# A change to a kernel

A Trainium2 kernel in Tile for eight cores. Each change is traced through the code before it is run; then its result is given, and at the end why.

## The inputs

From the reference program:

~~~python
D_MODEL = 1024
BATCH = 1
SEQ = 512
DEPTH = 1
CHUNK = 64
PLE_DIM = 256
HEAD_DIM = 64
SWA_HEADS = 8
SWA_KV_HEADS = 2
SWA_GROUP = SWA_HEADS // SWA_KV_HEADS
WINDOW = 128
SWA_BLOCK = WINDOW
FOX_HEADS = 8
FOX_BLOCK = 128
D_FF = 4 * D_MODEL
N_BRANCH = 2
RMS_EPS = 1e-6
SWA_Q = SWA_HEADS * HEAD_DIM
SWA_KV = SWA_KV_HEADS * HEAD_DIM
FOX_W = FOX_HEADS * HEAD_DIM
GATE_W = N_BRANCH * D_MODEL
SPLIT_POINTS = tuple(np.cumsum([SWA_Q, SWA_KV, SWA_KV, FOX_W, FOX_W, FOX_W, FOX_HEADS]).tolist())
D_IN = SPLIT_POINTS[-1] + GATE_W
kernel_name = "hybrid_swa_sink_fox_gated_block"
_drawn_inputs = setup_float32
def setup_float32(seed: int = 0) -> dict:
    key = jax.random.key(0)
    ks = jax.random.split(key, 18)
    def dense(k, fan_in, fan_out):
        return jax.random.normal(k, (DEPTH, fan_in, fan_out), jnp.float32) * fan_in ** -0.5
    def gain(k, shape):
        return 1.0 + 0.02 * jax.random.normal(k, shape, jnp.float32)
    return {
        "x": jax.random.normal(ks[0], (BATCH, SEQ, D_MODEL), jnp.float32),
        "p": jax.random.normal(ks[1], (DEPTH, BATCH, SEQ, PLE_DIM), jnp.float32),
        "g_mix": gain(ks[2], (DEPTH, D_MODEL)),
        "w_in": dense(ks[3], D_MODEL, D_IN),
        "b_forget": 3.0 + 0.5 * jax.random.normal(ks[4], (DEPTH, FOX_HEADS), jnp.float32),
        "swa_sinks": 0.5 * jax.random.normal(ks[5], (DEPTH, SWA_HEADS), jnp.float32),
        "w_br_swa": dense(ks[6], SWA_Q, D_MODEL),
        "w_br_fox": dense(ks[7], FOX_W, D_MODEL),
        "w_mix_out": dense(ks[8], D_MODEL, D_MODEL),
        "g_mlp": gain(ks[9], (DEPTH, D_MODEL)),
        "w_ff1": dense(ks[10], D_MODEL, D_FF),
        "w_ff2": dense(ks[11], D_FF, D_MODEL),
        "g_ple": gain(ks[12], (DEPTH, D_MODEL)),
        "w_ple_gate": dense(ks[13], D_MODEL, D_MODEL),
        "w_ple_proj": dense(ks[14], PLE_DIM, D_MODEL),
        "g_final": gain(ks[15], (D_MODEL,)),
    }
def setup_float32(seed=0):
    import zlib
    import numpy as np
    out = dict(_drawn_inputs(seed))
    spreads = {}
    factors = {'g_mix': 7.913,
     'swa_sinks': 8.0,
     'g_mlp': 9.432,
     'g_ple': 200.0,
     'g_final': 23.847,
     'p': 8.0,
     'w_ple_gate': 8.0,
     'w_ple_proj': 8.0}
    for name, (base, spread) in spreads.items():
        noise = np.random.default_rng([zlib.crc32(name.encode()), seed]).standard_normal(out[name].shape)
        drawn = base * np.exp(spread * noise) if base else spread * noise
        out[name] = __import__('jax').numpy.asarray(drawn.astype(out[name].dtype))
    for name, factor in factors.items():
        out[name] = (out[name] * factor).astype(out[name].dtype)
    return out
def setup_inputs():
    return {k: jnp.asarray(v).astype(jnp.bfloat16) for k, v in setup_float32(0).items()}
~~~

## The kernel

This version passes the check below.

~~~python
import concourse.bass as bass
from concourse import mybir
from concourse.masks import make_identity
BF = mybir.dt.bfloat16
F16 = mybir.dt.float16
F32 = mybir.dt.float32
AF = mybir.ActivationFunctionType
ALU = mybir.AluOpType
AX = mybir.AxisListType
ET = mybir.EngineType
ALL8 = ("core_a", "core_b", "hbm")
GROUPS = [list(range(8))]
EPS = 1e-6
NEG = -1e30
LNEXP = "natural_log_exp_and_others"
SIGM = "sigmoid_and_others"
def input_shard_spec():
    return {
        "p": (None, None, ALL8, None),
        "x": (None, ALL8, None),
        "b_forget": (None, ALL8),
        "swa_sinks": (None, ALL8),
        "w_ff1": (None, None, ALL8),
        "w_ff2": (None, ALL8, None),
    }
def kernel(tc, ins, outs):
    nc = tc.nc
    with (
        tc.sbuf_pool(name="sb", bufs=1) as sb,
        tc.sbuf_pool(name="wk", bufs=3) as wk,
        tc.psum_pool(name="ps", bufs=1) as pp,
        tc.manual_schedule(engines={ET.PE, ET.Activation, ET.DVE, ET.SP}),
    ):
        body(tc, nc, ins, outs[0], sb, wk, pp)
def body(tc, nc, ins, out, sb, wk, pp):
    V, S, G, T, D = nc.vector, nc.scalar, nc.gpsimd, nc.tensor, nc.sync
    def psA(name, dt=F32, shape=(128, 512)):
        return pp.tile(list(shape), dt, name=name, tag="A", bufs=4)
    def psB(name, dt=F32, shape=(128, 512)):
        return pp.tile(list(shape), dt, name=name, tag="B", bufs=2)
    def psC(name, dt=F32, shape=(128, 512)):
        return pp.tile(list(shape), dt, name=name, tag="C", bufs=2)
    def after(later, earlier):
        tc.add_manual_dep(later.ins, earlier.ins.name,
                          mybir.DependencyInfo(mybir.DependencyClass.Sync, mybir.DependencyReason.DATA),
                          reason="order of loads")
        return later
    S.preload_act_table_set(LNEXP)
    xo = sb.tile([64, 1024], BF, name="xo")
    S.dma_start(out=xo[:], in_=ins["x"][0])
    graw = sb.tile([8, 4, 128], BF, name="graw")
    gnames = ("g_mix", "g_mlp", "g_ple", "g_final")
    def load_g(i):
        src = ins[gnames[i]][:] if i == 3 else ins[gnames[i]][0]
        return (S if i == 0 else D).dma_start(out=graw[:, i, :], in_=src.rearrange("(k p) -> k p", p=128))
    load_g(0)
    bfo = sb.tile([128, 1], BF, name="bfo")
    S.dma_start(out=bfo[:], in_=ins["b_forget"][:, :].to_broadcast([128, 1]))
    wbr = sb.tile([128, 8, 1024], BF, name="wbr", tag="big16")
    def load_br(h):
        D.dma_start(out=wbr[0:64, h:h + 2, :], in_=ins["w_br_swa"][0, h * 64:(h + 2) * 64].rearrange("(h d) n -> d h n", d=64))
        D.dma_start(out=wbr[64:128, h:h + 2, :], in_=ins["w_br_fox"][0, h * 64:(h + 2) * 64].rearrange("(h d) n -> d h n", d=64))
    pid = D.partition_id()
    QA, QB, LA, LB, KH, KL, KB = (sb.tile([128, 512], F16, name=nm) for nm in ("QA", "QB", "LA", "LB", "KH", "KL", "KB"))
    sph = sb.tile([128, 4, 128], F16, name="sph")
    vz = sb.tile([128, 4, 3, 64], F16, name="vz")
    sinkc = sb.tile([128, 1], BF, name="sinkc")
    G.memset(sinkc[:], 0.0)
    w_in = ins["w_in"][0].rearrange("(k p) n -> p k n", p=128)
    wq = sb.tile([128, 8, 128], BF, name="wq")
    wkk = sb.tile([128, 8, 128], BF, name="wkk")
    wv = sb.tile([128, 8, 128], BF, name="wv")
    wf = sb.tile([128, 8, 1], BF, name="wf")
    wg = sb.tile([128, 8, 256], BF, name="wg")
    kv = (pid // 4) * 64
    D.dma_start(out=wq[:, :, 0:64], in_=w_in[:, :, bass.ds(pid * 64, 64)])
    D.dma_start(out=wq[:, :, 64:128], in_=w_in[:, :, bass.ds(pid * 64 + 768, 64)])
    D.dma_start(out=wkk[:, :, 0:64], in_=w_in[:, :, bass.ds(kv + 512, 64)])
    D.dma_start(out=wkk[:, :, 64:128], in_=w_in[:, :, bass.ds(pid * 64 + 1280, 64)])
    D.dma_start(out=wf[:], in_=w_in[:, :, bass.ds(pid + 2304, 1)])
    zero = sb.tile([128, 512], BF, name="zero")
    V.memset(zero[:], 0.0)
    slopes = sb.tile([128, 8], F32, name="slopes")
    for h in range(8):
        V.memset(slopes[:, h:h + 1], 2.0 ** (-(h + 1)))
    pid_s = S.partition_id()
    myslope = sb.tile([128, 1], F32, name="myslope")
    S.copy(myslope[:], slopes[:, bass.ds(pid_s, 1)])
    onesb = sb.tile([128, 128], BF, name="onesb")
    V.memset(onesb[:], 1.0)
    eps = sb.tile([128, 1], F32, name="eps")
    V.memset(eps[:], EPS)
    ramp = sb.tile([128, 32], BF, name="ramp")
    V.tensor_tensor_scan(ramp[:], onesb[:, 0:32], zero[:, 0:32], 0.0, op0=ALU.add, op1=ALU.add)
    rampT = sb.tile([128, 32], BF, name="rampT")
    V.transpose(rampT[:], ramp[:])
    idb = sb.tile([128, 128], BF, name="idb")
    V.memset(idb[:], 0.0)
    for i in range(4):
        r = slice(32 * i, 32 * i + 32)
        V.tensor_tensor(idb[r, r], ramp[r, :], rampT[r, :], op=ALU.is_equal)
    def warm(n, w=512):
        t = psB("warm")
        for _ in range(n):
            T.matmul(t[:, 0:w], zero[:, 0:128], zero[:, 0:w], start=True, stop=True)
    warm(4)
    xops = [psA("xops", BF, (128, 4, 64)) for _ in range(2)]
    for k in range(8):
        T.transpose(xops[k // 4][:, k % 4, :], xo[:, k * 128:(k + 1) * 128], idb[0:64, 0:64])
    gps = psC("gps", BF, (128, 4, 8))
    gT = sb.tile([128, 32], F32, name="gT")
    T.transpose(gps[:, 0, :], graw[:, 0, :], idb[0:8, 0:8])
    V.tensor_copy(gT[:, 0:8], gps[:, 0, :])
    def gB(i, k0, k1, w=64):
        return gT[:, 8 * i + k0:8 * i + k1].unsqueeze(2).to_broadcast([128, k1 - k0, w])
    def rstd_tail(sp, nm):
        ln = sb.tile([128, 64], F32, name="ln" + nm)
        S.activation(ln[:], sp[:], AF.Ln, bias=eps[:], scale=1.0 / 1024)
        r = sb.tile([128, 64], F32, name="r" + nm)
        S.activation(r[:], ln[:], AF.Exp, scale=-0.5)
        return r
    def stat_mm(sp, sq, k0, k1):
        for k in range(k0, k1):
            T.matmul(sp[:], onesb[:], sq[:, k, :], start=k == 0, stop=k == 7)
    H = ((0, 4), (4, 8))
    PIECES = ((0, 2), (2, 4), (4, 8))
    def norm_mul(nm, hg, r):
        u = []
        for i, (a, b) in enumerate(PIECES):
            t = sb.tile([128, b - a, 64], F16, name=f"{nm}{i}")
            last = V.tensor_tensor(t[:], hg[:, a:b, :], r[:].unsqueeze(1).to_broadcast([128, b - a, 64]), op=ALU.mult)
            u.append(t)
        return u, last
    def gather_u(u, nm, tag):
        res = []
        for i, (a, b) in enumerate(PIECES):
            t = sb.tile([128, b - a, 8, 64], F16, name=f"{nm}{i}", tag=f"{tag}{i}")
            with tc.collective(replica_groups=GROUPS, shared_outs=[t[:]], sems=1, stream=f"{nm}{i}") as cc:
                (recv,) = cc.sems
                inc = cc.remote_dma_broadcast_einops(t[:], u[i][:], remote_sem=recv, repeat="R p k f -> S p k R f")
                cc.wait_inc(recv, inc, acquire=[t[:]])
            res += [t[:, k] for k in range(b - a)]
        return res
    sq1 = sb.tile([128, 8, 64], BF, name="sq1")
    xg = sb.tile([128, 8, 64], F32, name="xg")
    ssp1 = psC("ssp1", F32, (128, 64))
    for i, (a, b) in enumerate(H):
        S.activation(sq1[:, a:b], xops[i][:], AF.Square)
        V.tensor_tensor(xg[:, a:b], xops[i][:], gB(0, a, b), op=ALU.mult)
        if i == 0:
            warm(1, 128)
        stat_mm(ssp1, sq1, a, b)
    r1 = rstd_tail(ssp1, "1")
    u1, last_u1 = norm_mul("u1", xg, r1)
    warm(5)
    ua = gather_u(u1, "ua", "ug")
    def load_w(t, ap, k0, k1, dep=None):
        r = ap.rearrange("(k p) n -> p k n", p=128)
        i = D.dma_start(out=t[:, k0:k1, :], in_=r[:, k0:k1, :])
        if dep is not None:
            after(i, dep)
    after(D.dma_start(out=wv[:, :, 0:64], in_=w_in[:, :, bass.ds(kv + 640, 64)]), last_u1)
    D.dma_start(out=wv[:, :, 64:128], in_=w_in[:, :, bass.ds(pid * 64 + 1792, 64)])
    D.dma_start(out=sinkc[0:1, :], in_=ins["swa_sinks"][:, :])
    for i in range(2):
        D.dma_start(out=wg[:, i * 4:i * 4 + 4, :], in_=w_in[:, i * 4:i * 4 + 4, bass.ds(pid * 256 + 2312, 256)])
    for i in range(1, 4):
        load_g(i)
    po = sb.tile([64, 256], BF, name="po")
    D.dma_start(out=po[:], in_=ins["p"][0, 0])
    for h in range(0, 8, 2):
        load_br(h)
    wmix = sb.tile([128, 8, 1024], BF, name="wmix")
    for k in range(0, 4):
        load_w(wmix, ins["w_mix_out"][0], k, k + 1)
    tri = sb.tile([128, 512], F16, name="tri")
    G.memset(tri[:], 1.0)
    G.affine_select(out=tri[:], in_=tri[:], compare_op=ALU.is_ge, fill=0.0, base=0,
                    pattern=[[1, 512]], channel_multiplier=-1)
    cmask = sb.tile([128, 128], BF, name="cmask")
    G.memset(cmask[:], 0.0)
    G.affine_select(out=cmask[:], in_=cmask[:], compare_op=ALU.is_ge, fill=NEG, base=0,
                    pattern=[[-1, 128]], channel_multiplier=1)
    dist = sb.tile([128, 256], F32, name="dist")
    G.iota(dist[:], [[-1, 256]], base=128, channel_multiplier=1, allow_small_or_imprecise_dtypes=True)
    idh = sb.tile([128, 128], F16, name="idh")
    V.tensor_copy(idh[:], idb[:])
    dmask = sb.tile([128, 256], BF, name="dmask")
    V.scalar_tensor_tensor(dmask[:], dist[:], -1.0, dist[:], op0=ALU.mult, op1=ALU.min)
    V.memset(dmask[0:64, 192:256], NEG)
    V.memset(dmask[64:128, 0:64], NEG)
    dslope = sb.tile([128, 128], BF, name="dslope")
    V.tensor_scalar(dslope[:], idb[:], myslope[:], None, op0=ALU.mult)
    losel = sb.tile([64, 1], F32, name="losel")
    V.memset(losel[:], 0.0)
    V.memset(losel[0:2, :], -1.0)
    V.memset(losel[0:1, :], 0.0)
    V.memset(sph[:], 0.0)
    G.memset(QA[64:128, :], 0.0)
    G.memset(LA[64:128, :], 0.0)
    G.memset(LB[0:64, :], 0.0)
    G.memset(LB[0:3, :], 1.0)
    G.memset(QB[0:64, :], 0.0)
    G.memset(vz[:, :, 1, :], 0.0)
    qp = psA("qp")
    kp = psA("kp")
    def qk_mm(w, p, k0, k1):
        for k in range(k0, k1):
            T.matmul(p[:], w[:, k, :], ua[k], start=k == 0, stop=k == 7)
    def f_mm():
        for t in range(4):
            for k in range(8):
                T.matmul(fps[:, t:t + 1], ua[k][:, 2 * t:2 * t + 2, :], wf[:, k, :], start=k == 0, stop=k == 7)
    vps = []
    def v_mm(i):
        p = psB("vps", F32, (128, 2, 128))
        for t in range(2):
            for k in range(8):
                T.matmul(p[:, t, :], ua[k][:, 4 * i + 2 * t:4 * i + 2 * t + 2, :], wv[:, k, :], start=k == 0, stop=k == 7)
        vps.append(p)
    A_, B_, ALL = slice(0, 64), slice(64, 128), slice(0, 128)
    def hi_part(hi, p, r, sc=1.0):
        S.activation(hi[r, :], p[r, :], AF.Copy, scale=sc)
    def lo_part(lo, p, hi, r, sc=1.0):
        V.scalar_tensor_tensor(lo[r, :], p[r, :], sc, hi[r, :], op0=ALU.mult, op1=ALU.subtract)
    fps = psC("fps", F32, (128, 4))
    lf, na, sp = (sb.tile([128, 4], F32, name=nm) for nm in ("lf", "na", "sp"))
    def sp_in():
        V.tensor_scalar(lf[:], fps[:], bfo[:], None, op0=ALU.add)
        V.scalar_tensor_tensor(na[:], lf[:], -1.0, lf[:], op0=ALU.mult, op1=ALU.min)
    def sp_act():
        S.activation(na[:], na[:], AF.Exp)
        S.activation(na[:], na[:], AF.Ln, bias=1.0)
    def sp_hi():
        V.scalar_tensor_tensor(sp[:], lf[:], 0.0, na[:], op0=ALU.min, op1=ALU.subtract)
        V.tensor_scalar(sph[:, :, 0:2], sp[:].unsqueeze(2).to_broadcast([128, 4, 2]), -1.0, None, op0=ALU.mult)
        V.scalar_tensor_tensor(sph[:, :, 2], sp[:], -1.0, sph[:, :, 0], op0=ALU.mult, op1=ALU.subtract)
    def v_out(eng, i):
        (S.copy if eng is S else V.tensor_copy)(vz[:, 2 * i:2 * i + 2, 0:3:2, :],
                                                vps[i][:].rearrange("p t (h d) -> p t h d", h=2))
    cps = psC("cps")
    chi = sb.tile([64, 512], F16, name="chi")
    def dec_mm():
        for t in range(4):
            T.matmul(cps[:, t * 128:512], sph[:, t, :], tri[:, 0:512 - t * 128], start=t == 0, stop=t == 3)
    def c_hi():
        S.copy(chi[:], cps[0:64, :])
    def c_lo():
        V.scalar_tensor_tensor(KB[0:64, :], chi[:], losel[:], cps[0:64, :], op0=ALU.mult, op1=ALU.add)
    def kb_copy():
        G.tensor_copy(KB[64:128, :], KH[64:128, :])
    oT = psC("oT")
    oS = sb.tile([128, 512], F16, name="oS")
    gsend = sb.tile([128, 2, 512], F16, name="gsend")
    class Unit:
        def __init__(self, half, n):
            self.half, self.n = half, n
            self.kb0 = (n - 1 if n else 0) if half == 0 else 0
            self.nk = n + 1 - self.kb0
            self.w = self.nk * 128
        def scores(self):
            qs = slice(self.n * 128, (self.n + 1) * 128)
            ks = slice(self.kb0 * 128, (self.n + 1) * 128)
            w = self.w
            s = self.s = psA("s")
            if self.half == 0:
                T.matmul(s[:, 0:w], QA[:, qs], KH[:, ks], start=True, stop=False)
                T.matmul(s[:, 0:w], LA[:, qs], KH[:, ks], start=False, stop=False)
                T.matmul(s[:, 0:w], QA[:, qs], KL[:, ks], start=False, stop=False)
                T.matmul(s[:, 0:w], dslope[:], dmask[:, 256 - w:256], start=False, stop=True)
                T.matmul(s[:, w:w + 1], onesb[:], sinkc[:], start=True, stop=True)
                self.we = w + 1
            else:
                T.matmul(s[:, 0:w], QB[:, qs], KH[:, ks], start=True, stop=False)
                T.matmul(s[:, 0:w], QB[:, qs], KL[:, ks], start=False, stop=False)
                T.matmul(s[:, w - 128:w], idb[:], cmask[:], start=False, stop=False)
                T.matmul(s[:, 0:w], LB[:, qs], KB[:, ks], start=False, stop=True)
                self.we = w
        def rmax(self):
            self.nm = wk.tile([128, 1], F32, name="nm", bufs=6)
            V.tensor_reduce(self.nm[:], self.s[:, 0:self.we], axis=AX.X, op=ALU.max, negate=True)
        def exp(self):
            self.P = wk.tile([128, 513], F16, name="P", bufs=6)
            self.rs = wk.tile([128, 1], F32, name="rs", bufs=6)
            S.activation(self.P[:, 0:self.we], self.s[:, 0:self.we], AF.Exp, bias=self.nm[:], accum_out=self.rs[:])
        def diag(self):
            rc = wk.tile([128, 1], F32, name="rc", bufs=6)
            V.reciprocal(rc[:], self.rs[:])
            self.dr = wk.tile([128, 128], F16, name="dr", bufs=6)
            V.tensor_scalar(self.dr[:], idh[:], rc[:], None, op0=ALU.mult)
        def trans(self):
            self.pt = psB("pt")
            for j in range(self.nk):
                T.matmul(self.pt[:, j * 128:(j + 1) * 128], self.P[:, j * 128:(j + 1) * 128], self.dr[:], start=True, stop=True)
        def evac(self, eng):
            self.PT = wk.tile([128, 512], F16, name="PT", bufs=8)
            (S.copy if eng is S else V.tensor_copy)(self.PT[:, 0:self.w], self.pt[:, 0:self.w])
        def pv(self):
            h, n = self.half, self.n
            for j in range(self.nk):
                T.matmul(oT[:, n * 128:(n + 1) * 128], vz[:, self.kb0 + j, h:h + 2, :],
                         self.PT[:, j * 128:(j + 1) * 128], start=False, stop=False, skip_group_check=True)
    gall = sb.tile([128, 16, 64], F16, name="gall")
    def gate_act(b, gp):
        r = S.activation(gsend[:, b, :], gp[:], AF.Sigmoid)
        dst = gall[:].rearrange("p (r b) f -> p b r f", b=2)[:, b]
        with tc.collective(replica_groups=GROUPS, shared_outs=[gall[:]], sems=1, stream=f"g{b}") as cc:
            (recv,) = cc.sems
            inc = cc.remote_dma_broadcast_einops(dst, gsend[:, b, :], remote_sem=recv, rearrange="R p (S f) -> S p R f")
            cc.wait_inc(recv, inc, acquire=[dst])
        return r
    A = [Unit(0, n) for n in range(4)]
    B = [Unit(1, n) for n in range(4)]
    T.matmul(oT[:], zero[:, 0:128], zero[:], start=True, stop=False, skip_group_check=True)
    gp = [psC("gp0"), None]
    def gate_part(b, k0, k1):
        if gp[b] is None:
            gp[b] = psA("gp1")
        for k in range(k0, k1):
            T.matmul(gp[b][:], wg[:, k, b * 128:(b + 1) * 128], ua[k], start=k == 0, stop=k == 7)
    qk_mm(wkk, kp, 0, 2)
    qk_mm(wq, qp, 0, 2)
    qk_mm(wq, qp, 2, 4)
    qk_mm(wkk, kp, 2, 4)
    f_mm()
    qk_mm(wq, qp, 4, 8)
    sp_in()
    sp_act()
    sp_hi()
    qk_mm(wkk, kp, 4, 8)
    hi_part(QB, qp, B_, 0.125)
    hi_part(QA, qp, A_, 0.125)
    lo_part(LB, qp, QB, B_, 0.125)
    dec_mm()
    hi_part(KH, kp, ALL)
    lo_part(LA, qp, QA, A_, 0.125)
    v_mm(0)
    kb_copy()
    c_hi()
    lo_part(KL, kp, KH, ALL)
    c_lo()
    A[3].scores()
    v_out(V, 0)
    A[2].scores()
    A[3].rmax()
    B[3].scores()
    A[2].rmax()
    A[3].exp()
    A[2].exp()
    A[3].diag()
    B[2].scores()
    B[3].rmax()
    A[3].trans()
    gate_part(0, 0, 2)
    A[2].diag()
    B[3].exp()
    B[2].rmax()
    B[0].scores()
    A[1].scores()
    A[3].evac(S)
    B[3].diag()
    B[2].exp()
    B[0].rmax()
    v_mm(1)
    A[1].rmax()
    B[0].exp()
    B[2].diag()
    A[1].exp()
    B[0].diag()
    B[3].trans()
    v_out(V, 1)
    B[1].scores()
    B[3].evac(S)
    A[1].diag()
    B[0].trans()
    A[3].pv()
    A[0].scores()
    B[1].rmax()
    B[0].evac(S)
    A[1].trans()
    B[2].trans()
    B[1].exp()
    A[0].rmax()
    B[0].pv()
    gate_part(0, 2, 4)
    A[1].evac(V)
    A[0].exp()
    B[2].evac(V)
    A[1].pv()
    A[2].trans()
    B[3].pv()
    B[1].diag()
    A[2].evac(S)
    B[2].pv()
    A[0].diag()
    B[1].trans()
    A[2].pv()
    A[0].trans()
    B[1].evac(V)
    gate_part(0, 4, 6)
    A[0].evac(S)
    B[1].pv()
    V.tensor_copy(oS[:, 128:512], oT[:, 128:512])
    A[0].pv()
    S.preload_act_table_set(SIGM)
    last_o = V.tensor_copy(oS[:, 0:128], oT[:, 0:128])
    oall = sb.tile([128, 8, 64], F16, name="oall")
    with tc.collective(replica_groups=GROUPS, shared_outs=[oall[:]], sems=1, stream="o") as cc:
        (recv,) = cc.sems
        inc = cc.remote_dma_broadcast_einops(oall[:], oS[:], remote_sem=recv, rearrange="R p (S f) -> S p R f")
        cc.wait_inc(recv, inc, acquire=[oall[:]])
    gate_part(0, 6, 8)
    last_g = gate_act(0, gp[0])
    gate_part(1, 0, 2)
    gate_part(1, 2, 4)
    gate_part(1, 4, 6)
    gate_part(1, 6, 8)
    last_g = gate_act(1, gp[1])
    S.preload_act_table_set(LNEXP)
    for k in range(4, 8):
        load_w(wmix, ins["w_mix_out"][0], k, k + 1, {4: last_o, 6: last_g}.get(k))
    w1 = sb.tile([128, 8, 512], BF, name="w1")
    for k in range(0, 8, 2):
        load_w(w1, ins["w_ff1"][0], k, k + 2)
    wproj = sb.tile([128, 2, 1024], BF, name="wproj")
    load_w(wproj, ins["w_ple_proj"][0], 0, 2)
    t1 = sb.tile([128, 8, 64], F16, name="t1")
    t2 = sb.tile([128, 8, 64], F16, name="t2")
    mixed = sb.tile([128, 8, 64], F16, name="mixed")
    for a, b in H:
        ya = psA("ya", F32, (128, 4, 64))
        yb = psA("yb", F32, (128, 4, 64))
        for m in range(a, b):
            ms = slice(m * 128, (m + 1) * 128)
            for h in range(8):
                T.matmul(ya[:, m - a, :], wbr[0:64, h, ms], oall[0:64, h, :], start=h == 0, stop=h == 7)
                T.matmul(yb[:, m - a, :], wbr[64:128, h, ms], oall[64:128, h, :], start=h == 0, stop=h == 7)
        V.tensor_tensor(t1[:, a:b], ya[:], gall[:, a:b, :], op=ALU.mult)
        V.tensor_tensor(t2[:, a:b], yb[:], gall[:, 8 + a:8 + b, :], op=ALU.mult)
        V.tensor_tensor(mixed[:, a:b], t1[:, a:b], t2[:, a:b], op=ALU.add)
    def proj64(p, w, src, k0, k1, m0=0, m1=8):
        for m in range(m0, m1):
            for k in range(k0, k1):
                T.matmul(p[:, m - m0, :], w[:, k, m * 128:(m + 1) * 128], src[:, k, :], start=k == k0, stop=k == k1 - 1)
    mp = []
    for a, b in H:
        p = psB("mp", F32, (128, 4, 64))
        T.matmul(p[:], zero[:, 0:128], zero[:, 0:256], start=True, stop=False, skip_group_check=True)
        for m in range(a, b):
            T.matmul(p[:, m - a, :], xo[:, m * 128:(m + 1) * 128], idb[0:64, 0:64], start=False, stop=False, skip_group_check=True)
        mp.append(p)
    gps = psC("gps2", BF, (128, 3, 8))
    for i in range(3):
        T.transpose(gps[:, i, :], graw[:, 1 + i, :], idb[0:8, 0:8])
    V.tensor_copy(gT[:, 8:32], gps[:])
    pops = psC("pops", BF, (128, 2, 64))
    for k in range(2):
        T.transpose(pops[:, k, :], po[:, k * 128:(k + 1) * 128], idb[0:64, 0:64])
    poT = sb.tile([128, 2, 64], BF, name="poT")
    V.tensor_copy(poT[:], pops[:])
    def mix_mm(i, k0, k1):
        a, b = H[i]
        for m in range(a, b):
            for k in range(k0, k1):
                T.matmul(mp[i][:, m - a, :], wmix[:, k, m * 128:(m + 1) * 128], mixed[:, k, :], start=False, stop=False,
                         skip_group_check=True)
    h1 = sb.tile([128, 8, 64], F32, name="h1")
    hg1 = sb.tile([128, 8, 64], F32, name="hg1")
    sq2 = sb.tile([128, 8, 64], BF, name="sq2")
    ssp2 = psC("ssp2", F32, (128, 64))
    mix_mm(0, 0, 4)
    mix_mm(1, 0, 4)
    mix_mm(0, 4, 8)
    mix_mm(1, 4, 8)
    for i, (a, b) in enumerate(H):
        S.activation(sq2[:, a:b], mp[i][:], AF.Square)
        V.tensor_tensor(hg1[:, a:b], mp[i][:], gB(1, a, b), op=ALU.mult)
        stat_mm(ssp2, sq2, a, b)
    r2 = rstd_tail(ssp2, "2")
    u2, last_u2 = norm_mul("u2", hg1, r2)
    for i, (a, b) in enumerate(H):
        S.copy(h1[:, a:b], mp[i][:])
    ub = gather_u(u2, "ub", "ug")
    w2 = sb.tile([128, 4, 1024], BF, name="w2")
    for k in range(4):
        load_w(w2, ins["w_ff2"][0], k, k + 1, last_u2 if k == 0 else None)
    wple = sb.tile([128, 8, 1024], BF, name="wple")
    for k in range(8):
        load_w(wple, ins["w_ple_gate"][0], k, k + 1)
    pjp = psC("pjp", F32, (128, 8, 64))
    for m in range(8):
        for k in range(2):
            T.matmul(pjp[:, m, :], wproj[:, k, m * 128:(m + 1) * 128], poT[:, k, :], start=k == 0, stop=k == 1)
    pj = sb.tile([128, 8, 64], F32, name="pj")
    S.copy(pj[:], pjp[:])
    warm(2)
    aT = sb.tile([128, 4, 512], F16, name="aT")
    fp = [psA("fp") for _ in range(4)]
    for k0, k1 in ((0, 2), (2, 4)):
        for m in range(4):
            for k in range(k0, k1):
                T.matmul(fp[m][:], w1[:, k, m * 128:(m + 1) * 128], ub[k], start=k == 0, stop=False)
    for m in range(4):
        for k in range(4, 8):
            T.matmul(fp[m][:], w1[:, k, m * 128:(m + 1) * 128], ub[k], start=False, stop=k == 7)
        rl = wk.tile([128, 512], F16, name="rl")
        S.activation(rl[:], fp[m][:], AF.Relu, scale=1.0 / 16)
        V.tensor_tensor(aT[:, m, :], rl[:], rl[:], op=ALU.mult)
    CH = [(0, 2), (2, 4), (4, 6), (6, 7), (7, 8)]
    recvs = []
    h2 = sb.tile([128, 8, 64], F32, name="h2")
    hg2 = sb.tile([128, 8, 64], F32, name="hg2")
    sq3 = sb.tile([128, 8, 64], BF, name="sq3")
    ssp3 = psC("ssp3", F32, (128, 64))
    def ff2_mm(dp, m, k0, k1, t0=0, t1=512):
        for k in range(k0, k1):
            T.matmul(dp[:], w2[:, k, m * 128:(m + 1) * 128], aT[:, k, t0:t1], start=k == 0, stop=k == 3)
    def ff2_chunk(c):
        a, b = CH[c]
        n = b - a
        ds_ = wk.tile([128, n, 512], F16, name=f"ds{n}", bufs=3 if n == 2 else 2)
        if c == 4:
            for i, (f, t0) in enumerate(((V.tensor_copy, 0), (S.copy, 256))):
                dp = psA("dp", F32, (128, 256))
                ff2_mm(dp, a, 0, 4, t0, t0 + 256)
                f(ds_[:, 0, t0:t0 + 256], dp[:])
        elif c == 0:
            dps = [psA("dp") for _ in range(2)]
            for k0, k1 in ((0, 3), (3, 4)):
                for m in range(2):
                    ff2_mm(dps[m], m, k0, k1)
            V.tensor_copy(ds_[:, 0, :], dps[0][:])
            S.copy(ds_[:, 1, :], dps[1][:])
        else:
            for m in range(a, b):
                dp = psA("dp")
                ff2_mm(dp, m, 0, 4)
                if m % 2 or m == 6:
                    S.copy(ds_[:, m - a, :], dp[:])
                else:
                    V.tensor_copy(ds_[:, m - a, :], dp[:])
        dr_ = wk.tile([128, 8, n, 64], F16, name=f"drr{n}", bufs=3 if n == 2 else 2)
        with tc.collective(replica_groups=GROUPS, shared_outs=[dr_[:]], sems=1, stream=f"d{c}") as cc:
            (recv,) = cc.sems
            inc = cc.remote_dma_broadcast_einops(dr_[:], ds_[:], remote_sem=recv, rearrange="R p m (S f) -> S p R m f")
            cc.wait_inc(recv, inc, acquire=[dr_[:]])
        recvs.append(dr_)
    def sum_chunk(c):
        a, b = CH[c]
        sp2 = psB("sp2", F32, (128, b - a, 64))
        for r in range(8):
            T.matmul(sp2[:], idh[:], recvs[c][:, r, :, :], start=r == 0, stop=r == 7)
        V.scalar_tensor_tensor(h2[:, a:b, :], sp2[:], 256.0, h1[:, a:b, :], op0=ALU.mult, op1=ALU.add)
        S.activation(sq3[:, a:b], h2[:, a:b], AF.Square)
    for c in range(5):
        ff2_chunk(c)
    for c in range(4):
        sum_chunk(c)
    V.tensor_tensor(hg2[:, 0:4], h2[:, 0:4], gB(2, 0, 4), op=ALU.mult)
    sum_chunk(4)
    V.tensor_tensor(hg2[:, 4:8], h2[:, 4:8], gB(2, 4, 8), op=ALU.mult)
    stat_mm(ssp3, sq3, 0, 7)
    warm(1)
    stat_mm(ssp3, sq3, 7, 8)
    warm(4)
    r3 = rstd_tail(ssp3, "3")
    S.preload_act_table_set(SIGM)
    u3 = sb.tile([128, 8, 64], F16, name="u3")
    for a, b in H:
        V.tensor_tensor(u3[:, a:b], hg2[:, a:b], r3[:].unsqueeze(1).to_broadcast([128, 4, 64]), op=ALU.mult)
    th3 = sb.tile([128, 8, 64], F32, name="th3")
    ad = sb.tile([128, 8, 64], F32, name="ad")
    h3 = sb.tile([128, 8, 64], F32, name="h3")
    hg3 = sb.tile([128, 8, 64], BF, name="hg3")
    sq4 = sb.tile([128, 8, 64], BF, name="sq4")
    ssp4 = psC("ssp4", F32, (64, 1))
    PARTS = ((0, 3), (3, 6), (6, 8))
    lps = []
    for a, b in PARTS:
        lp = psA("lp", F32, (128, b - a, 64))
        proj64(lp, wple, u3, 0, 8, a, b)
        lps.append(lp)
    ops = [psB("op", BF, (64, 512)) for _ in range(2)]
    for i, (a, b) in enumerate(PARTS):
        S.activation(th3[:, a:b], lps[i][:], AF.Sigmoid)
        if i == 1:
            S.activation(sq4[:, 0:3], h3[:, 0:3], AF.Square)
        V.tensor_tensor(ad[:, a:b], th3[:, a:b], pj[:, a:b], op=ALU.mult)
        V.tensor_tensor(h3[:, a:b], ad[:, a:b], h2[:, a:b], op=ALU.add)
        if i == 1:
            G.tensor_tensor(sq4[:, a:b], h3[:, a:b], h3[:, a:b], op=ALU.mult)
        if i == 2:
            S.preload_act_table_set(LNEXP)
            V.tensor_tensor(sq4[:, a:b], h3[:, a:b], h3[:, a:b], op=ALU.mult)
        (V if i == 2 else G).tensor_tensor(hg3[:, a:b], h3[:, a:b], gB(3, a, b), op=ALU.mult)
    for k in range(8):
        T.matmul(ssp4[:], sq4[:, k, :], onesb[:, 0:1], start=k == 0, stop=k == 7)
        if k == 2:
            warm(1)
    for k in range(8):
        T.transpose(ops[k // 4][:, k % 4 * 128:k % 4 * 128 + 128], hg3[:, k, :], idb[:])
    r4 = sb.tile([64, 1], F32, name="r4")
    ln4 = sb.tile([64, 1], F32, name="ln4")
    S.activation(ln4[:], ssp4[:], AF.Ln, bias=eps[0:64], scale=1.0 / 1024)
    S.activation(r4[:], ln4[:], AF.Exp, scale=-0.5)
    ob = sb.tile([64, 1024], BF, name="ob")
    S.activation(ob[:, 0:512], ops[0][:], AF.Copy, scale=r4[:])
    V.tensor_scalar(ob[:, 512:1024], ops[1][:], r4[:], None, op0=ALU.mult)
    oall2 = sb.tile([64, 8, 1024], BF, name="oall2", tag="big16")
    with tc.collective(replica_groups=GROUPS, shared_outs=[oall2[:]], sems=1, stream="z") as cc:
        (recv,) = cc.sems
        inc = cc.remote_dma_broadcast_einops(oall2[:], ob[:], remote_sem=recv, repeat="R p f -> S p R f")
        cc.wait_inc(recv, inc, acquire=[oall2[:]])
    ov = out[0].rearrange("(r p) f -> p r f", p=64)
    D.dma_start(out=ov[:, 0:4], in_=oall2[:, 0:4])
    S.dma_start(out=ov[:, 4:8], in_=oall2[:, 4:8])
~~~

## The check

Each version is built for the chip and then run in the instruction-level simulator with its race detector on. The run must end, and the outputs must be finite and agree with the reference within bounds. A version can fail by a data race, a semaphore race, a deadlock, NaN or inf, wrong values, a read of memory that it has not written, or a refusal by the build. The simulator fills memory that was never written with NaN and refuses most reads of bytes that still belong to an earlier tile. Tile gives a tile its slot at its first write; tiles of one tag take their slots in the order in which the code first writes them, while other ready work may be reordered; a deadlock over slots is found when the kernel is built.

## Change 1, to the kernel above

~~~diff
--- before.py
+++ after.py
@@ -1,5 +1,6 @@
 import concourse.bass as bass
 from concourse import mybir
+from concourse.libnrt import PhysicalAddress, get_dma_mask_from_physical, logical_to_physical_core_id
 from concourse.masks import make_identity
 BF = mybir.dt.bfloat16
 F16 = mybir.dt.float16
@@ -609,8 +610,17 @@
     oall2 = sb.tile([64, 8, 1024], BF, name="oall2", tag="big16")
     with tc.collective(replica_groups=GROUPS, shared_outs=[oall2[:]], sems=1, stream="z") as cc:
         (recv,) = cc.sems
-        inc = cc.remote_dma_broadcast_einops(oall2[:], ob[:], remote_sem=recv, repeat="R p f -> S p R f")
-        cc.wait_inc(recv, inc, acquire=[oall2[:]])
+        for arm in tc.SwitchCoreId([ET.Pool], n=256):
+            rank = arm.logical % 8
+            def phys(r):
+                return logical_to_physical_core_id(arm.logical - rank + r, arm.node_id_4)
+            to = PhysicalAddress.from_phys(phys(0), node_id=arm.node_id_4)
+            cc.remote_dma(oall2[:, rank, :], ob[:], remote_sem=recv, pid=to.pnc, routing_id=to.rid,
+                          dma_engine_mask=get_dma_mask_from_physical(arm.pa.phys, to.phys))
+            if rank == 0:
+                n = sum(get_dma_mask_from_physical(phys(r), to.phys).bit_count() for r in range(8))
+                cc.wait_inc(recv, n, acquire=[oall2[:]])
     ov = out[0].rearrange("(r p) f -> p r f", p=64)
-    D.dma_start(out=ov[:, 0:4], in_=oall2[:, 0:4])
-    S.dma_start(out=ov[:, 4:8], in_=oall2[:, 4:8])
+    with tc.If(pid == 0):
+        D.dma_start(out=ov[:, 0:4], in_=oall2[:, 0:4])
+        D.dma_start(out=ov[:, 4:8], in_=oall2[:, 4:8])
~~~

### Trace

1. The diff, hunk by hunk.
- Imports: `PhysicalAddress`, `get_dma_mask_from_physical`, `logical_to_physical_core_id`. No memory is touched.
- Stream "z": the broadcast of `ob` into `oall2` and its `wait_inc` on every core go. A `tc.SwitchCoreId([ET.Pool], n=256)` comes in, with one `cc.remote_dma` per arm into `oall2[:, rank, :]` of one target, and a `wait_inc` only where `rank == 0`. Buffers: `ob` [64,1024] BF, `oall2` [64,8,1024] BF in tag "big16", semaphore `recv`.
- Output: the two stores of `oall2` into `ov` go under `tc.If(pid == 0)`, and the second moves from `S` to `D`.

2. Addresses of the send. `rank = arm.logical % 8`, and `phys(r)` maps logical core `arm.logical - rank + r`. For logical 0: rank 0, target phys(0). For logical 3: rank 3, base 0, target core 0, slice `oall2[:, 3, :]`. For logical 7: rank 7, slice 7. For logical 11: rank 3, base 8, target core 8. The eight slices of core 0 are each written once, 64 partitions by 1024 BF elements, which is 2048 bytes, equal in shape to `ob[:]`. The removed broadcast used "R p f -> S p R f", so source R landed in index R. The row order is therefore unchanged.

3. The late-bound name: `phys` closes over `arm` and `rank` in the loop. It is called within the same trip, so it sees that trip's values. No arm uses another arm's rank.

4. Could core 0 wait for a wrong count? Each sender passes `get_dma_mask_from_physical(arm.pa.phys, to.phys)`. The wait sums `get_dma_mask_from_physical(phys(r), to.phys).bit_count()` for r from 0 to 7. If sender r's `arm.pa.phys` equals `phys(r)`, these are the same eight masks. The Trainium skill, in DMA: Bandwidth & Descriptors, says that each participating engine posts a strongly ordered +1 after its data. Under one increment per engine in the mask, the sum is exactly the full total, and no seven senders can reach it. The body of `cc.remote_dma` is left out, so its unit of increment is not confirmed by a printed line; nothing printed contradicts the sum.

5. Does rank 0's own slice arrive? Its arm also sends, with the target equal to itself, and the r = 0 term counts it. The send precedes the wait in the same arm, so core 0 does not wait for something that it has yet to issue.

6. Cores 1 to 7 have no `wait_inc`. Does their semaphore carry unmatched increments? All targets are phys(0), so their `recv` receives none. No later collective uses stream "z". There is no ambiguous wait here.

7. The slot: `oall2` shares "big16" with `wbr`, at bufs=1. `wbr` is [128,8,1024] BF, 16 KiB per partition, and `oall2` is the same 16 KiB. The last readers of `wbr` are the `ya` and `yb` matmuls, which on each core precede `mixed`, the FFN exchange and `ob`. `shared_outs=[oall2[:]]` is kept, so the collective still declares the destination for its readiness exchange. Core 0's slice of every `d{c}` exchange depends on its own passage beyond those matmuls as well: `ob` on any core depends on `recvs` with core 0's `ds_`, which depends on `ub`, `mp` and `mixed`. So a peer's write into core 0's `oall2` follows core 0's reads of `wbr` through data too. The suspicion of a race over the slot closes on that chain.

8. The readers of `oall2`: core 0's two stores on SP follow `wait_inc(..., acquire=[oall2[:]])`. The wait sits in a Pool arm and the read in an If on SP; Tile makes the semaphore between the declared accesses. Other cores skip the read, so their unwritten `oall2` is not touched.

9. Is `pid` usable in the condition? `pid = D.partition_id()` is an SP value. Both stores are now on `D`, so the old `S.dma_start`, which would need the ScalarE value, is gone. The two stores cover r 0 to 3 and 4 to 7, rows 0 to 255 and 256 to 511. SP issue is legal for plain copies: the Trainium skill, in its DMA page, gives simple stores to HWDGE.

10. What writes `out` on the other cores? Before the change, every core wrote all 512 rows of its own `out[0]`: `ov = out[0].rearrange("(r p) f -> p r f", p=64)` with no core index. `input_shard_spec` shards inputs only; no printed line shards the output or shares one `out` among cores. After the change, for pid 1, 4 and 7 the condition is false and no instruction of the kernel writes `out`. Its bytes on those seven cores stay as they were, and the simulator fills memory never written with NaN. Which core's output the comparison takes is left out of the printed lines. If all copies are compared, seven are NaN; if core 0's copy alone stands for the result, its content is complete.

11. Weighing. Addresses, slot reuse and the read after the wait close on printed lines; the receive count holds on the condition of step 4. What remains certain on every schedule is that seven cores leave their `out` unwritten, where the passing kernel filled it on all eight. The check demands finite outputs of a kernel for eight cores, so the forecast is NaN in the outputs of cores 1 to 7. The main doubt is whether only core 0's copy is compared, with a lesser doubt over how the builder takes a wait in a single arm.

Verdict before the run: it produces NaN or inf (chance of passing: 42 in 100).

### Result

The version passed the check.

## Why change 1 passed

A near version read memory that it had not written, or went out of bounds:

~~~text
concourse.bass_interp.WorkerFailure: Worker process crashed during simulation: 2 (exit code 1), 3 (exit code 1), 4 (exit code 1), 5 (exit code 1), 6 (exit code 1), 7 (exit code 1), 8 (exit code 1)
Worker 2 raised RuntimeError: Attempt to read data for sbuf tensor oall2_1276 (id: 158) accessed memory that's potentially conflicting with
- wbr_112 (line 60, id: 9)
(The other workers' errors are in this exception's `raised`, and on stderr.)
~~~

From that version to this one:

~~~diff
--- before.py
+++ after.py
@@ -622,4 +622,5 @@
                 cc.wait_inc(recv, n, acquire=[oall2[:]])
     ov = out[0].rearrange("(r p) f -> p r f", p=64)
-    D.dma_start(out=ov[:, 0:4], in_=oall2[:, 0:4])
-    S.dma_start(out=ov[:, 4:8], in_=oall2[:, 4:8])
+    with tc.If(pid == 0):
+        D.dma_start(out=ov[:, 0:4], in_=oall2[:, 0:4])
+        D.dma_start(out=ov[:, 4:8], in_=oall2[:, 4:8])
~~~

The easiest place to break is `oall2` on cores 1 to 7. Every arm sends to `phys(0)`, so only rank 0's `oall2` receives rows. On the other cores the slot of tag "big16" still holds `wbr`.

The near version ran both stores on every core. Workers 2 to 8 crashed, and the one printed in full, worker 2, names the pair: a read of `oall2_1276` over bytes of `wbr_112`. Worker 1 is not in the list and is likely core 0. `with tc.If(pid == 0):` now encloses both stores, so no other core reads `oall2`. In the kernel before the change, the broadcast filled it on all eight.

On core 0 the stores follow `acquire=[oall2[:]]` for a count `n` that sums the eight senders' masks. As called here, `cc.wait_inc` executes nothing itself. A reader after the join waits for the largest total over the arms, and the join pads the other arms, so cores 1 to 7 do not hang at the end.

The rule is the checker's, shown by the message: most reads of bytes that still belong to an earlier tile are refused. The pass also shows that an `out` unwritten by cores 1 to 7 is accepted; likely core 0's result is what counts, though no printed line says so. A chip was not run.

The trace in hindsight. Step 11 went wrong. Step 10 rightly left open "Which core's output the comparison takes", yet step 11 called the unwritten `out` "certain on every schedule" and forecast NaN from it. That the bytes are unwritten was certain; that they are examined was assumed. The printed code pointed the other way: every arm gathers to `phys(0)`, and `tc.If(pid == 0)` makes that one core write all 512 rows. The passing version has those seven unwritten copies, and they did no harm.

Step 8 found the decisive guard, "Other cores skip the read", but gave it no weight. Its "wait sits in a Pool arm" is false, as is step 5's reliance on the send preceding the wait: `cc.wait_inc`, as called here, only declares a count. Step 6 is right that cores 1 to 7 receive no increments, but it missed the padding at the join, which meets the count that a reader after the join waits for; this also removes step 11's "lesser doubt". Step 7's chain through `ds_`, `ub` and `mixed` stands.

To carry over. When an all-to-all broadcast becomes a gather to one core, check that every later read of the destination is confined to that core, since elsewhere the reused slot still holds the earlier tile. Do not count an output left unwritten on the other cores as a fault before establishing that it is examined.
